# A change to a kernel

A Trainium2 kernel in Tile. Each change is traced through the code before it is run; then its result is given, and at the end why.

## The inputs

From the reference program:

~~~python
D_MODEL = 1024
BATCH = 1
SEQ = 1024
DEPTH = 1
HEAD_DIM = 64
W_FOX = (D_MODEL * 3 // 8) // HEAD_DIM * HEAD_DIM
N_HEADS_FOX = W_FOX // HEAD_DIM
CONV_CH = D_MODEL // 4
W_DIL = D_MODEL - W_FOX - CONV_CH
N_HEADS_DIL = W_DIL // HEAD_DIM
DILATION_PAIRS = ((128, 1), (512, 4), (2048, 16))
CONV_K = 31
FFN_CONV_K = 3
D_FF = ((8 * D_MODEL // 3 + 127) // 128) * 128
Q_BLOCK = 128
EPS = 1e-6
OFF_QA = 0
OFF_KA = OFF_QA + W_FOX
OFF_VA = OFF_KA + W_FOX
OFF_FA = OFF_VA + W_FOX
OFF_QB = OFF_FA + N_HEADS_FOX
OFF_KB = OFF_QB + W_DIL
OFF_VB = OFF_KB + W_DIL
OFF_GV = OFF_VB + W_DIL
OFF_GG = OFF_GV + CONV_CH
N_IN = OFF_GG + CONV_CH
kernel_name = 'hybrid_fox_dilated_conformer_convffn'
_first_inputs = setup_inputs
_narrow_inputs = setup_inputs
~~~

The reference program's inputs, by name, type and shape:

~~~text
x: float32 [1, 1024, 1024]
ln1_g: float32 [1, 1024]
w_in: float32 [1, 1024, 2822]
b_forget: float32 [1, 6]
g_out_fox: float32 [1, 384]
g_out_dil: float32 [1, 384]
conv_w: float32 [1, 31, 256]
conv_b: float32 [1, 256]
cnorm_g: float32 [1, 256]
cnorm_b: float32 [1, 256]
w_o: float32 [1, 1024, 1024]
ln2_g: float32 [1, 1024]
w_up: float32 [1, 1024, 5632]
ffn_conv_w: float32 [1, 3, 5632]
ffn_conv_b: float32 [1, 5632]
w_down: float32 [1, 2816, 1024]
g_final: float32 [1024]
~~~

## The kernel

This version passes the check below. Parts that the changes do not touch are left out, as marked.

~~~python
from itertools import chain
from contextlib import ExitStack, nullcontext
import concourse.bass as bass
import concourse.tile as tile
from concourse import mybir
from concourse._compat import with_exitstack
F32 = mybir.dt.float32
F32R = mybir.dt.float32r
BF16 = mybir.dt.bfloat16
AF = mybir.ActivationFunctionType
ALU = mybir.AluOpType
PSUM = bass.MemoryType.PSUM
P = 128
S = 1024
D = 1024
DT = D // P
NT = S // P
HALF = 512
NFOX = 6
NPAIR = 3
DFF = 2816
NFF = DFF // P
EPS = 1e-6
BIG = 1e30
WS = (2, 2, 0.6, 2, 0.6, 2, 0.6, 2)
WT = (1.4, 1.0, 1.8, 1.4, 1.4, 1.4, 2.2, 0.2)
TOTAL = sum(WS) + sum((n // 2 + 1) * w for n, w in enumerate(WT))
# ... lines 28 to 40 stand in the diff
C_FB = C_FW + 3 * 44
C_BF = C_FB + 44
N_PAR = C_BF + NFOX
@with_exitstack
def hybrid_trunk(ctx: ExitStack, tc: tile.TileContext, xT, par, win, wvf, wo, wup, wdn,
                 tri, ident, dtab, outT):
    nc = tc.nc
    V, A, G, T = nc.vector, nc.scalar, nc.gpsimd, nc.tensor
    cp = ctx.enter_context(tc.tile_pool(name="cp", bufs=1))
    wp = ctx.enter_context(tc.tile_pool(name="wp", bufs=4))
    ap_ = ctx.enter_context(tc.tile_pool(name="ap", bufs=16))
    dram = ctx.enter_context(tc.tile_pool(name="dram", bufs=1, space=bass.MemoryType.DRAM))
    A.preload_act_table_set("natural_log_exp_and_others")
    prm = cp.tile([P, N_PAR], F32, name="prm")
    onf = cp.tile([P, P], F32, name="onf")
    V.memset(onf, 1.0)
    epst = cp.tile([P, 1], F32, name="epst")
    V.memset(epst, EPS)
    def ln_exp_set():
        tc.keep_in_program_order(A.preload_act_table_set("natural_log_exp_and_others"))
    def col(c):
        return prm[:, c:c + 1]
    def act_tile(name, dt=F32R):
        return ap_.tile([P, S], dt, tag="act", name=name, bufs=16)
    def pair_tile(name, shape=None, dt=F32R):
        return ap_.tile(shape or [P, S], dt, tag="pair", name=name, bufs=8)
    def load_w(src, kt, name, hi_eng=None, lo_eng=None):
        with tc.high_priority():
            raw = wp.tile([P, 4, P], F32, tag="raw", name=f"raw_{name}", bufs=2)
            nc.sync.dma_start(raw[:, 0:kt, :], src)
            hi = wp.tile([P, 4, P], F32R, tag="wh", name=f"wh_{name}", bufs=3)
            lo = wp.tile([P, 4, P], F32R, tag="wl", name=f"wl_{name}", bufs=3)
            if hi_eng is G:
                G.tensor_scalar(hi[:, 0:kt], raw[:, 0:kt], 1.0, 0.0, op0=ALU.mult, op1=ALU.add)
            elif hi_eng is V:
                V.tensor_copy(hi[:, 0:kt], raw[:, 0:kt])
            else:
                A.copy(hi[:, 0:kt], raw[:, 0:kt])
            (lo_eng or G).tensor_sub(lo[:, 0:kt], raw[:, 0:kt], hi[:, 0:kt].bitcast(F32))
        return [(hi[:, j, :], lo[:, j, :]) for j in range(kt)]
    def load_chunk(src, kt, name, **kw):
        w = []
        for k0 in range(0, kt, 4):
            n = min(4, kt - k0)
            w += load_w(src[:, k0:k0 + n, :], n, f"{name}_{k0}", **kw)
        return w
    def mm3(ps, w, x, sl, first, last, **kw):
        wh, wl = w
        xh, xl = x
        T.matmul(ps, lhsT=wh, rhs=xh[:, sl], start=first, stop=False, **kw)
        T.matmul(ps, lhsT=wh, rhs=xl[:, sl], start=False, stop=False, **kw)
        T.matmul(ps, lhsT=wl, rhs=xh[:, sl], start=False, stop=last, **kw)
# ... lines 93 to 98 left out
        for _ in gen:
            pass
    def mm_all(ps, ws, xs, sl):
        drain(mm_gen(ps, ws, xs, sl))
    def colsum(ps, *srcs):
        for n, o in enumerate(srcs):
            T.matmul(ps, lhsT=onf, rhs=o, start=n == 0, stop=n == len(srcs) - 1)
    def rsqrt(out, ps, n_mean, v, t):
        A.activation(t, ps, AF.Ln, scale=1.0 / n_mean, bias=epst)
        V.tensor_scalar(v, ps, -0.5 / n_mean, -0.5 * EPS, op0=ALU.mult, op1=ALU.add)
        A.activation(out, t, AF.Exp, scale=-0.5)
        V.tensor_mul(t, out, out)
        V.tensor_mul(t, t, v)
        V.scalar_tensor_tensor(out, t, 1.5, out, op0=ALU.add, op1=ALU.mult)
    HS = [slice(0, HALF), slice(HALF, S)]
    xh_ = [[], []]
    def X(e, i, sl=slice(0, HALF)):
        return xh_[i][e // 2][:, e % 2, sl]
    YORD = (6, 7, 0, 1, 2, 3, 4, 5)
    with ExitStack() as cb_:
        bp = cb_.enter_context(tc.tile_pool(name="bp", bufs=1))
# ... lines 120 to 123 left out
        trf = bp.tile([P, P], F32, tag="tr", name="trf", bufs=1)
# ... lines 125 to 134 left out
            return ps1.tile([P, HALF], F32, tag="sc", name=name, bufs=5)
        def pt_ps(name):
            return ps1.tile([P, HALF], F32, tag="sc", name=name, bufs=5)
# ... lines 138 to 141 left out
        order = (12, 14, 13, 15)
        xs = []
        acc = bp.tile([P, S], F32, tag="cbA", name="xacc", bufs=1)
        wq = [[], []]
        gps = [[mm_ps("gv0a"), mm_ps("gv0b")], [s_ps("gg0a"), s_ps("gg0b")]]
        sq = None
        for k in range(DT):
# ... lines 149 to 167 left out
            else:
                if k % 2 == 1:
                    sq = bp.tile([P, 2, S], F32, tag="VS", name=f"sq{k}", bufs=3)
# ... lines 171 to 174 left out
        r1b = cp.tile([P, S], F32, tag="rb", name="r1b", bufs=1)
# ... lines 176 to 179 left out
        for r in range(2):
            for to in range(2):
                src, dst = slice(64 * r, 64 * r + 64), slice(64 * to, 64 * to + 64)
# ... lines 183 to 222 left out
        for g in range(4):
            raw = sp_tile(f"wvr{g}", [P, 2, 390])
# ... lines 225 to 231 left out
        VS = [bp.tile([P, NT, 4, 64], F32R, tag="VS", name=f"VS{p}", bufs=3) for p in range(NPAIR)]
        gate_mul(0)
        taps = conv_taps(0)
        for t in range(NT):
            ps = (s_ps if t % 2 else mm_ps)(f"vps{t}")
            sl = slice(P * t, P * t + P)
# ... lines 238 to 244 left out
            for p in range(NPAIR):
                src = vf[:, P * p:P * p + P].rearrange("p (h d) -> p h d", d=64)
# ... lines 247 to 251 left out
        def proj_q(pr, out):
# ... lines 253 to 255 left out
            for i in range(2):
                ps = mm_ps(f"qps{pr}_{i}")
                yield from mm_gen(ps, w, xs, HS[i])
                qs = bp.tile([P, HALF], F32, tag="ev", name=f"qs{pr}_{i}", bufs=2)
# ... lines 260 to 278 left out
        def proj_v(pr, out):
# ... lines 280 to 283 left out
            def turn_v(i, vs):
# ... lines 285 to 287 left out
                src = tp.rearrange("p (t h d) -> p t h d", t=4, d=64)
# ... lines 289 to 307 left out
        def attention(pr, a, bias, fox, y, ahead):
            (QH, QL), (KH, KL), VSp = a["Q"], a["K"], a["V"]
            steps = [(i, h) for i in range(NT // 2) for h in range(2)]
            ws, todo = {}, []
            den = [bp.tile([P, 8], F32, tag="den", name=f"den{pr}_{f}", bufs=3) for f in range(2)]
            def scores(qi):
                nk = P * (qi + 1)
                qsl = slice(P * qi, nk)
# ... lines 316 to 351 left out
                row = bp.tile([8, P], F32, tag="tr", name=f"row{pr}_{f}", bufs=1)
                A.copy(row, tp[0:8, 0:P])
                nc.sync.dma_start(rdd[pr][f], row)
            def divide(i):
                r = bp.tile([P, 256], F32, tag="rdb", name=f"rdb{pr}_{i}", bufs=1)
                for h in range(2):
                    n = 4 * h + 2 * (i % 2)
                    src = rdd[pr][i // 2][n:n + 2].rearrange("(o a) s -> o (a s)", o=1)
# ... lines 360 to 376 left out
            def values(i, h, m, av, phl):
                for kk in range(2):
                    kt = 2 * m + kk
                    vt = VSp[:, kt, 2 * h:2 * h + 2, :].rearrange("p f d -> p (f d)")
                    full = m < i or kk == 0
                    o = av[:, 0:256] if full else av[:, P:256]
                    r = slice(256 * kk, 256 * kk + 256 if full else 384)
                    T.matmul(o, lhsT=vt, rhs=phl[0][:, r], start=kt == 0, stop=False)
                    T.matmul(o, lhsT=vt, rhs=phl[1][:, r], start=False, stop=kt == 2 * i + 1)
            def finish(i, h, m, av, phl):
                values(i, h, m, av, phl)
                if m < i:
                    return
                ro = slice(64 * h, 64 * h + 64)
                rx = slice(64 - 64 * h, 128 - 64 * h)
                tmp = bp.tile([P, 256], F32, tag="yt", name=f"yt{pr}_{i}_{h}", bufs=1)
                with tc.high_priority():
                    A.copy(tmp[ro], av[rx])
                    V.tensor_add(y[ro, 256 * i:256 * i + 256], av[ro], tmp[ro])
                if (i % 2, h) == (1, 1):
                    todo.pop()()
                    divide(i)()
                    a.get("half", lambda i: None)(i // 2)
# ... lines 400 to 429 left out
        at = {pr: {} for pr in range(6)}
# ... lines 431 to 434 left out
        ab, z, t2, pl_ = small("lf_a"), small("lf_z"), small("lf_t"), small("lf_p")
        V.tensor_scalar(ab, fgv, -1.0, None, op0=ALU.mult)
        V.tensor_tensor(ab, ab, fgv, op=ALU.min)
        A.activation(z, ab, AF.Exp)
        V.tensor_scalar(t2, z, 2.0, None, op0=ALU.add)
# ... lines 440 to 445 left out
        V.scalar_tensor_tensor(pl_, pl_, 1.0, z, op0=ALU.add, op1=ALU.mult)
        V.tensor_scalar(ab, fgv, 0.0, None, op0=ALU.min)
# ... lines 448 to 466 left out
        def decay(h):
            t = cp.tile([P, S], F32, tag="rb2", name=f"cb{h}", bufs=1) if h % 2 else \
                bp.tile([P, S], F32, tag="cbA", name=f"cb{h}", bufs=1)
            src = st["cd"][:, h, :].rearrange("(o t) s -> o t s", o=1)
            nc.sync.dma_start(t.rearrange("p (t s) -> p t s", s=P), src.broadcast_to([P, NT, P]))
            return t
        def conv_norm(i):
            q, both = [], []
            def add():
                both.append(bp.tile([P, HALF], F32, tag="ev", name=f"cs{i}", bufs=2))
                G.tensor_add(both[0], yc[0][:, HS[i]], yc[1][:, HS[i]])
# ... lines 478 to 483 left out
            def squares():
                for c in range(2):
                    q.append(bp.tile([P, HALF], F32, tag="ph" if c else "pl", name=f"cq{i}{c}", bufs=2))
                    A.activation(q[c], yc[c][:, HS[i]], AF.Square)
                G.tensor_add(q[0], q[0], q[1])
            def scale():
                ps = pt_ps(f"cvar{i}")
                colsum(ps, q[0])
                rb = bp.tile([P, HALF], F32, tag="ev", name=f"crb{i}", bufs=2)
# ... lines 493 to 500 left out
        def group_norm(ys, i, name):
# ... lines 502 to 509 left out
            rb = bp.tile([P, HALF], F32, tag="ev", name=f"{name}r{i}", bufs=2)
# ... lines 511 to 515 left out
        def split(dst, src, g=None, halves=(0, 1)):
# ... lines 517 to 545 left out
        def after(gen, acts):
            for n, _ in enumerate(gen):
                yield
                if n in acts:
                    acts[n]()
# ... lines 551 to 554 left out
        def fill3():
            acc = cp.tile([P, S], F32, tag="rb2", name="rfacc", bufs=1)
# ... lines 557 to 562 left out
            def norm(i):
                ps = pt_ps(f"rfps{i}")
                colsum(ps, acc[:, HS[i]])
                rb = bp.tile([P, HALF], F32, tag="ev", name=f"rf{i}", bufs=2)
# ... lines 567 to 575 left out
        def last_fill():
            for part in range(2):
                for e in range(DT):
                    yield from out(e, 0, part)
                    if part:
                        acc = r2b_[0][:, HS[0]]
# ... lines 582 to 585 left out
                    elif e == 0:
                        r2b_.append(cp.tile([P, S], F32, tag="rb", name="r2b", bufs=1))
        drain(between(proj_q(0, at[0]), taps, 2))
        st["cd"] = decay_sums()
        at[0]["V"] = VS[0]
        drain(between(proj_k(0, at[0]), taps, 2))
        def start(pr):
            fox = pr < 3
            y = cp.tile([P, S], F32, tag="rb2", name="y4", bufs=1) if pr == 4 else y_tile(f"y{pr}")
            (yf if fox else yd).append(y)
            if fox:
                bias = [decay(2 * pr), decay(2 * pr + 1)]
            else:
# ... lines 599 to 601 left out
                bias = [st["tab"]] * 2
            def ahead():
                if pr < 5:
                    drain(fills[pr])
                    mains[pr + 1] = start(pr + 1)
                    for _ in range(AHEAD[1] if pr else 1):
                        yield next(mains[pr + 1])
# ... lines 609 to 634 left out
        ps = pt_ps("r2ps0")
        colsum(ps, r2b[:, HS[0]])
        half_rsqrt(r2b[:, HS[0]], ps, D, "r20")
        for e in range(2, DT):
            drain(out(e, 1, 0))
        y_last = [yhl[k][1] for k in YORD[4:8]]
    fp = ctx.enter_context(tc.tile_pool(name="fp", bufs=1, reuse_waits="tile"))
    ps2 = ctx.enter_context(tc.tile_pool(name="ps2", bufs=8, space=PSUM, reuse_waits="tile"))
    def bank(name):
        return ps2.tile([P, HALF], F32, tag="up", name=name, bufs=8)
    def cb_tile(name, shape=None, dt=F32):
        return fp.tile(shape or [P, 2, HALF], dt, tag="cb", name=name, bufs=12)
    def x_tile(name):
        return fp.tile([P, 2, HALF], F32, tag="x", name=name, bufs=4)
    def ur_tile(name, shape=None):
        return fp.tile(shape or [P, S], F32, tag="ur", name=name, bufs=2)
    ring = []
    START = "RwwwwRw"
    def raw_tile(name, shape=None):
        ring.append(START[len(ring)] if len(ring) < len(START) else ring[-7])
        if ring[-1] == "R":
            return wp.tile(shape or [P, 4, P], F32, tag="raw", name=name, bufs=2)
        return fp.tile(shape or [P, 4, P], F32, tag="rw2", name=name, bufs=5)
    tb = [x_tile(f"tb{k}") for k in range(4)]
    sq2 = ur_tile("sq2", [P, 2, HALF])
    r2vt = cp.tile([P, 2, HALF], F32, tag="rb2", name="r2vt", bufs=1)
    comb = {}
    def half_pair(name, pool, dt=F32):
        if pool == "a":
            return ap_.tile([P, 2, HALF], dt, tag="act", name=name, bufs=16)
        return cb_tile(name, None, dt)
    low = []
    def comb_low():
        if low:
            low.pop()()
    def comb_split(b, k, src):
        t = half_pair(f"{b}_{k}", place[b, k], F32R)
        A.copy(t[:, 0, :], src)
        comb_low()
        def f():
# ... lines 675 to 701 stand in the diff
    def wsplit(j, n, t, nk=4, eng=G, later=None):
        with tc.high_priority():
            wcount[0] += 1
            pool, tag, b = (fp, "x", 1) if wcount[0] % 4 == 0 else (wp, "", 3)
            hi = pool.tile([P, 4, P], F32R, tag=f"{tag}wh", name=f"wh{j}_{n}", bufs=b)[:, 0:nk]
            lo = pool.tile([P, 4, P], F32R, tag=f"{tag}wl", name=f"wl{j}_{n}", bufs=b)[:, 0:nk]
            A.copy(hi, t)
            f = lambda: eng.tensor_sub(lo, t, hi.bitcast(F32))
            if later is None:
                f()
# ... lines 712 to 722 stand in the diff
        pool = max(free, key=lambda p: free[p])
        assert free[pool] > 0
        free[pool] -= 1
        if pool == "a":
# ... lines 727 to 764 stand in the diff
        A.activation(cc, ur, AF.Identity, scale=col(wc + 2), bias=col(C_FB + NFF * v + j))
    def conv_tap(j, ur, cc, v, d):
        wc = C_FW + 3 * (NFF * v + j)
        V.scalar_tensor_tensor(cc[:, d:], ur[:, 0:S - d], col(wc + 2 - d), cc[:, d:],
                               op0=ALU.mult, op1=ALU.add)
    def cg_tile(j):
        return cp.tile([P, S], F32, tag="rb", name=f"cg{j}", bufs=1)
    def cv_tile(j):
# ... lines 773 to 780 stand in the diff
        b11, b12, b21, b22 = b1[:, 0], b1[:, 1], b2[:, 0], b2[:, 1]
        tiles = []
        def diffs():
            nc.sync.dma_start(td[p][:, 0, :], b11)
            nc.sync.dma_start(td[p][:, 5:7, :], b2)
            tiles.extend((x_tile(f"ta{p}"), x_tile(f"tb{p}")))
            ta, tb = tiles
            V.tensor_sub(ta[:, 1], b22, b12)
            V.tensor_sub(tb[:, 0], b12, b11)
        def sums():
            ta, tb = tiles
            V.tensor_add(ta[:, 0], ta[:, 1], b11)
# ... lines 793 to 811 stand in the diff
    ur, gated, tail = {}, {}, {}
    def after(j, n, new=None):
        urg, urv = ur[j]
        if n == 0:
            gated[j] = (new or cg_tile)(j), cv_tile(j)
        cg, cv = gated[j]
        if n == 0:
            conv_first(j, urv, cv, 1)
            conv_tap(j, urv, cv, 1, 1)
        elif n == 1:
            conv_first(j, urg, cg, 0)
            conv_tap(j, urv, cv, 1, 2)
        elif n == 2:
            conv_tap(j, urg, cg, 0, 1)
        elif n == 3:
            conv_tap(j, urg, cg, 0, 2)
        elif n == 4:
# ... lines 829 to 835 stand in the diff
            raw[j, b] = raw_tile(f"a{b}_{j}")
            nc.sync.dma_start(raw[j, b], src)
        def wsums(j, n):
            a11, a12, a21, a22 = (raw.get((j, b)) for b in (11, 12, 21, 22))
            if n == 1:
                raw[j, "s1"] = raw_tile(f"s1_{j}")
                V.tensor_add(raw[j, "s1"], a21, a22)
            elif n == 2:
                raw[j, "s2"] = raw_tile(f"s2_{j}")
                V.tensor_sub(raw[j, "s2"], raw[j, "s1"], a11)
            elif n == 3:
                V.tensor_sub(a21, a11, a21)
            else:
                raw[j, "s4"] = raw_tile(f"s4_{j}")
                V.tensor_sub(raw[j, "s4"], a12, raw[j, "s2"])
        SRC = {1: 11, 4: 22, 6: "s2", 7: 21, 5: "s1", 2: 12, 3: "s4"}
        def prep(g):
            j, n = FIRST + g // NP, SORD[g % NP]
            if j < n_last:
                hl[g] = wsplit(j, n, raw[j, SRC[n]], eng=G if (g - FRONT) % NP in (4, 5) else V)
        def evict(j, k):
            if k == 0:
                M[j, "u1"] = cp.tile([P, HALF], F32, tag="rb2", name=f"u1_{j}", bufs=1)
                A.copy(M[j, "u1"], M[j, "A"])
            elif k == 2:
                ur[j] = [None, ur_tile(f"urv{j}")]
                A.copy(ur[j][1][:, HS[0]], M[j, "A"])
            elif k == 3:
                h0 = ur[j][1][:, HS[0]]
                V.tensor_add(h0, M[j, 7], h0)
                V.tensor_sub(h0, h0, M[j, 4])
            elif k == 4:
                h1 = ur[j][1][:, HS[1]]
                A.copy(h1, M[j, "A"])
                V.tensor_add(h1, M[j, 7], h1)
            elif k == 5:
                ur[j][0] = ur_tile(f"urg{j}")
                V.tensor_add(ur[j][0][:, HS[0]], M[j, 2], M[j, "u1"])
            elif k == 6:
                A.copy(ur[j][0][:, HS[1]], M[j, "A"])
# ... lines 876 to 883 left out
        for g in range(FRONT):
# ... lines 885 to 887 left out
        for j in range(FIRST, n_last):
            nxt = j + 1 < n_last
            for k, n in enumerate(SORD):
                g = (j - FIRST) * NP + k
                if k == 0:
                    M[j, "A"] = bank(f"mA_{j}")
                elif n in (4, 7, 2):
                    M[j, n] = bank(f"m{n}_{j}")
                if n in (4, 7, 2):
                    prod(M[j, n], n, hl[g])
                else:
                    prod(M[j, "A"], n, hl[g], first=n == 1, skip_group_check=True)
                if k:
                    evict(j, k - 1)
                elif j > FIRST:
                    evict(j - 1, 6)
                if nxt and k == 0:
# ... lines 905 to 907 left out
                if nxt and k == 3:
                    wsums(j + 1, 1)
                if nxt and k == 4:
                    wsums(j + 1, 2)
                if nxt and k == 5:
                    load(j + 1, 12)
                    wsums(j + 1, 3)
                prep(g + FRONT)
                if k < 4:
                    after(j - 1, k + 1)
                if k >= 4 and tail.get(j - 1):
                    tail[j - 1].pop(0)()
                if k == 6:
# ... lines 921 to 958 stand in the diff
    acc2 = r2b[:, HS[1]]
    g1 = [half_pair(f"g1_{k}", "c") for k in range(4)]
    b11, b21 = [[tb[k][:, r, :] for k in range(4)] for r in range(2)]
    b12, b22 = [[g1[k][:, r, :] for k in range(4)] for r in range(2)]
    def slot_load(s):
        j, i, q = slots[s]
        src = wo[i][:, 4:8] if j == "o" else wup[j + NFF * (q % 2)][:, 4 * (q // 2):4 * (q // 2) + 4]
        raws[s] = raw_tile(f"d{s}")
        nc.sync.dma_start(raws[s], src)
    def slot_prep(s):
        ws_[s] = wsplit("s", s, raws.pop(s), eng=G if s < 11 else V, later=later)
    def slot_mm(s):
        j, i, q = slots[s]
        w = ws_.pop(s)
        if j == "o":
            ps_[s] = bank(f"o{i}")
            prod(ps_[s], 0, w, x=y_last)
        elif i == 0:
            ps_[j, q] = bank(f"p{j}_{q}")
            prod(ps_[j, q], 1 if q < 2 else 2, w, skip_group_check=True)
        else:
            if j == 3 and q < 2:
                ps_[j, q + 4] = bank(f"p{j}_{q + 4}")
            prod(ps_[j, q % 2 + (4 if j == 3 else 0)], 5 if q < 2 else 3, w,
                 first=j == 3 and q < 2, skip_group_check=True)
    def slot_evict(s):
        j, i, q = slots[s]
        gone.add(s)
        if j == "o":
            x = X(i, 1)
            V.tensor_add(x, ps_[s], x)
            A.activation(acc2 if i == 0 else r2vt[:, 1] if i == DT - 1 else sq2[:, i % 2], x, AF.Square)
# ... lines 991 to 993 left out
        if (i, q) == (0, 2):
            ur[j] = [ur_tile(f"ur{j}_{c}") for c in range(2)] if j != 1 else \
                [cp.tile([P, S], F32, tag="rb2", name="ur1g", bufs=1), cb_tile("ur1v", [P, S])]
        u = ur[j][q - 2][:, HS[i]]
        if i == 0 or j == 3:
            A.copy(u, ps_[j, q + 2 * i])
            later.append(lambda: V.tensor_add(u, ps_[j, q - 2], u))
            return 1
        A.copy(u, ps_[j, q - 2])
        return 0
    def scaled(dst, e, i):
        V.scalar_tensor_tensor(dst, X(e, i), col(C_LN2 + e), r2b[:, HS[i]], op0=ALU.mult, op1=ALU.mult)
    def jobs_():
        for r, b in enumerate((b11, b21)):
            for k in range(4):
                def f(r=r, b=b, k=k):
                    scaled(b[k], 4 * r + k, 0)
                    comb_split(("b11", "b21")[r], k, b[k])
# ... lines 1012 to 1019 left out
            def f(k=k):
                scaled(b12[k], k, 1)
                V.tensor_sub(b12[k], b12[k], b11[k])
                comb_split("t1", k, b12[k])
            yield 0, 3, f
        for k in range(4):
            def f(k=k):
                scaled(b22[k], 4 + k, 1)
                comb_split("b22", k, b22[k])
# ... lines 1029 to 1046 left out
        def conv_gate(j):
            cg = gated[j][0] = x_tile(f"cg{j}").rearrange("p i s -> p (i s)")
# ... lines 1049 to 1055 left out
        def conv_end(j):
            comb_low()
            cg, cv = gated[j]
# ... lines 1059 to 1078 left out
        for first, gens in ((0, [combos(0)]), (0, [combos(1)]), (21, [conv_value(0), combos(2)]),
# ... lines 1080 to 1083 left out
            while True:
                got = []
                def f(gen=gen, got=got):
                    got.append(next(gen, None))
                    return got[0]
                yield first, None, f
                if got[0] is None:
                    break
    def pro_steps():
        for n in range(5):
            next(pro)
            yield 1
    def spread():
        todo = jobs_()
        job = next(todo)
        for s in range(FRONT):
            slot_load(s)
        for s in range(FRONT):
            slot_prep(s)
            slot_load(s + FRONT)
        while later:
            later.pop(0)()
        units = 0
        def work(units):
            nonlocal job
            while units > 0 and job and job[0] <= s:
                u = job[2]()
                units -= (job[1] if job[1] is not None else u) or 0
                job = next(todo, None)
            return units
        for s in range(len(slots)):
# ... lines 1115 to 1118 left out
            if 3 <= s < 2 + DT - 1:
                V.tensor_add(acc2, acc2, sq2[:, (s - 2) % 2])
                units -= 1
            n = s + FRONT
            if n < len(slots):
                slot_prep(n)
                units -= n >= 11
                if n + FRONT < len(slots):
                    slot_load(n + FRONT)
            else:
                units = work(99)
                assert job is None
                next(pro)
            units = work(units)
            while later:
                later.pop(0)()
        assert job is None
        slot_evict(len(slots) - 1)
# ... lines 1137 to 1248 stand in the diff
    import concourse.bacc as bacc
    from concourse.bass_utils import run_bass_kernel_spmd
    def arr(a):
        return np.asarray(a, dtype=np.float32)
    def cols(v):
        return arr(v).reshape(-1, P).T
    def chunks(w):
        k, n = w.shape
        return np.ascontiguousarray(w.reshape(k // P, P, n // P, P).transpose(2, 1, 0, 3))
    wi = arr(w_in)[0]
    blocks = [wi[:, 0:384], wi[:, 384:768], wi[:, 1158:1542], wi[:, 1542:1926],
              wi[:, 2310:2566], wi[:, 2566:2822], wi[:, 1926:2310]]
    win = chunks(np.concatenate(blocks, axis=1))
    wvf = np.ascontiguousarray(wi[:, 768:1158].reshape(4, 2, P, 390).transpose(0, 2, 1, 3))
# ... lines 1263 to 1269 stand in the diff
        cols(conv_b), cols(cnorm_g), cols(cnorm_b),
        arr(conv_w)[0].T.reshape(2, P, 31).transpose(1, 0, 2).reshape(P, 62),
        arr(ffn_conv_w)[0].T.reshape(44, P, 3).transpose(1, 0, 2).reshape(P, 132),
        cols(ffn_conv_b),
        np.broadcast_to(arr(b_forget)[0], (P, NFOX)),
    ], axis=1)
    xT = np.ascontiguousarray(arr(x)[0].T.reshape(DT, P, S))
    idx = np.arange(P)
    tri = (idx[:, None] <= idx[None, :]).astype(np.float32)
    delta = (S - P) + idx[:, None] - np.arange(S)[None, :]
    mult = ((delta >= 0) & (delta <= 128)).astype(np.int64) \
        + ((delta >= 0) & (delta <= 512) & (delta % 4 == 0)) \
        + ((delta >= 0) & (delta <= 2048) & (delta % 16 == 0))
    dtab = np.where(mult > 0, -np.log(np.maximum(mult, 1)), BIG).astype(np.float32)
    ins = dict(xT=xT, par=np.ascontiguousarray(par), win=win, wvf=wvf, wo=wo, wup=wup, wdn=wdn,
               tri=tri, ident=np.eye(P, dtype=np.float32), dtab=dtab)
    nc = bacc.Bacc("TRN2", target_bir_lowering=False, num_devices=1)
    aps = {k: nc.dram_tensor(f"in_{k}", v.shape, F32, kind="ExternalInput").ap() for k, v in ins.items()}
    aps["outT"] = nc.dram_tensor("outT", (DT, P, S), F32, kind="ExternalOutput").ap()
# ... lines 1289 to 1291 left out
    return np.ascontiguousarray(r.results[0]["outT"].reshape(D, S).T).reshape(1, S, D)
~~~

## The check

Each version is built for the chip and then run in the instruction-level simulator with its race detector on. The run must end, and the outputs must be finite and agree with the reference within bounds. A version can fail by a data race, a semaphore race, a deadlock, NaN or inf, wrong values, a read of memory that it has not written, or a refusal by the build. The simulator fills memory that was never written with NaN and refuses most reads of bytes that still belong to an earlier tile. Tile gives a tile its slot at its first write; tiles of one tag take their slots in the order in which the code first writes them, while other ready work may be reordered; a deadlock over slots is found when the kernel is built.

## Change 1, to the kernel above

~~~diff
--- before.py
+++ after.py
@@ -28,13 +28,9 @@
 AHEAD = (3, 1, 1), 2
 F1 = (9, 12, 14, 18, 21, 23, 27, 30)
 F3 = (2, 4, 6, 14, 1, 6, 10)
-FE = (0, 6, 6, 5)
-ORD = (1, 6, 7, 5, 4, 2, 3)
-UORD = (1, 6, 5, 3, 2, 7, 4)
-PARTS = ((0, 1, 2), (3, 4, 5), (6, 7, 8))
+DORD = (1, 7, 6, 4, 2, 5, 3)
+PARTS = ((0, 1, 2, 3), (4, 5, 6, 7), (8, 9, 10))
 NPR = sum(len(g) for g in PARTS)
-LAST = 2 * NPR
-NL = NFF - LAST
 C_LN1, C_LN2, C_GF, C_GFOX, C_GDIL = 0, 8, 16, 24, 27
 C_CB, C_CNG, C_CNB, C_CW = 30, 32, 34, 36
 C_FW = C_CW + 62
@@ -675,27 +671,6 @@
             V.tensor_sub(t[:, 1, :], src, t[:, 0, :].bitcast(F32))
             comb[b, k] = t
         low.append(f)
-    def wsum(j, src=None, n=4):
-        if src is None:
-            src = {11: wup[j][:, 0:4], 12: wup[j][:, 4:8],
-                   21: wup[NFF + j][:, 0:4], 22: wup[NFF + j][:, 4:8]}
-        def tile_(name):
-            return raw_tile(f"{name}_{j}")[:, 0:n]
-        def block(b):
-            t = tile_(f"a{b}")
-            nc.sync.dma_start(t, src[b])
-            return t
-        with tc.high_priority():
-            a11, a21, a22 = block(11), block(21), block(22)
-            s1 = tile_("s1")
-            V.tensor_add(s1, a21, a22)
-            s2 = tile_("s2")
-            V.tensor_sub(s2, s1, a11)
-            V.tensor_sub(a21, a11, a21)
-            a12 = block(12)
-            s4 = tile_("s4")
-            V.tensor_sub(s4, a12, s2)
-        return {1: a11, 2: a12, 3: s4, 4: a22, 5: s1, 6: s2, 7: a21}
     PROD = {1: "b11", 2: "b21", 3: "b22", 4: "t4", 5: "t1", 6: "t2", 7: "t3"}
     FULL = slice(0, HALF)
     wcount = [0]
@@ -712,11 +687,11 @@
             else:
                 later.append(f)
         return [(hi[:, k, :], lo[:, k, :]) for k in range(nk)]
-    def prod(ps, n, w, x=None, first=True, **kw):
+    def prod(ps, n, w, x=None, first=True, sl=FULL, **kw):
         x = x or [comb[PROD[n], k] for k in range(4)]
         x = [(t[:, 0, :], t[:, 1, :]) for t in x]
         for k in range(len(w)):
-            mm3(ps, w[k], x[k], FULL, first and k == 0, k == len(w) - 1, **kw)
+            mm3(ps, w[k], x[k], sl, first and k == 0, k == len(w) - 1, **kw)
     free = {"a": 0, "c": 0}
     place = {(b, k): "c" if b in ("t2", "t3", "t4") else "a" for b in PROD.values() for k in range(4)}
     def slot_tile(name, shape, dt=F32):
@@ -727,38 +702,6 @@
             return ap_.tile(shape, dt, tag="act", name=name, bufs=16), pool
         return cb_tile(name, shape, dt), pool
     td = [dram.tile([P, 7, HALF], F32, tag=f"td{p}", name=f"td{p}") for p in range(NPR)]
-    hd = [dram.tile([P, S], F32, tag=f"hd{p}", name=f"hd{p}") for p in range(NL)]
-    def up(j, then):
-        ws = wsum(j)
-        urg, urv = ur_tile(f"urg{j}"), ur_tile(f"urv{j}")
-        sc = cp.tile([P, 2, HALF], F32, tag="rb2", name=f"sc{j}", bufs=1)
-        u1, u2 = sc[:, 0, :], sc[:, 1, :]
-        h0, h1, g0, g1 = urv[:, HS[0]], urv[:, HS[1]], urg[:, HS[0]], urg[:, HS[1]]
-        M = {}
-        rules = [
-            (1, (), lambda: A.copy(u1, M[1])),
-            (2, (0,), lambda: V.tensor_add(g0, M[2], u1)),
-            (6, (0,), lambda: V.tensor_add(u2, M[6], u1)),
-            (5, (2,), lambda: V.tensor_add(h1, M[5], u2)),
-            (3, (3,), lambda: V.tensor_add(g1, M[3], h1)),
-            (7, (2,), lambda: V.tensor_add(h0, M[7], u2)),
-            (5, (4, 5), lambda: V.tensor_add(h1, M[5], h0)),
-            (4, (6,), lambda: V.tensor_sub(h0, h0, M[4])),
-        ]
-        done = set()
-        def evict():
-            for n, (m, need, f) in enumerate(rules):
-                if n not in done and m in M and done.issuperset(need):
-                    f()
-                    done.add(n)
-        for n in UORD:
-            w = wsplit(j, n, ws[n])
-            M[n] = bank(f"m{n}_{j}")
-            prod(M[n], n, w)
-            evict()
-            then(n)
-        assert len(done) == len(rules)
-        return urg, urv
     cvs = {}
     def conv_first(j, ur, cc, v):
         wc = C_FW + 3 * (NFF * v + j)
@@ -773,8 +716,6 @@
         cvs[j] = x_tile(f"cv{j}")
         return cvs[j].rearrange("p i s -> p (i s)")
     def store(j):
-        if j >= LAST:
-            return [lambda: nc.sync.dma_start(hd[j - LAST], cvs[j].rearrange("p i s -> p (i s)"))]
         if j % 2 == 0:
             return []
         p, b1, b2 = j // 2, cvs.pop(j - 1), cvs.pop(j)
@@ -793,19 +734,9 @@
             nc.sync.dma_start(td[p][:, 1:3, :], ta)
         def rest():
             ta, tb = tiles
-            G.tensor_sub(tb[:, 1], ta[:, 0], b21)
+            G.tensor_sub(tb[:, 1], b21, ta[:, 0])
             nc.sync.dma_start(td[p][:, 3:5, :], tb)
         return [diffs, sums, rest]
-    def gate(j, urg, urv):
-        cg, cv = cg_tile(j), cv_tile(j)
-        for ur, cc, v in ((urg, cg, 0), (urv, cv, 1)):
-            conv_first(j, ur, cc, v)
-            for d in (1, 2):
-                conv_tap(j, ur, cc, v, d)
-        A.activation(cg, cg, AF.Silu)
-        V.tensor_mul(cv, cv, cg)
-        for f in store(j):
-            f()
     SORD = (1, 4, 6, 7, 5, 2, 3)
     FIRST, FRONT = 4, 3
     NP = len(SORD)
@@ -829,7 +760,7 @@
             A.activation(cg, cg, AF.Silu)
             V.tensor_mul(cv, cv, cg)
             tail[j] = store(j)
-    def pipeline(n_last):
+    def pipeline(n_last, hook):
         hl, M, raw = {}, {}, {}
         def load(j, b):
             src = {11: wup[j][:, 0:4], 12: wup[j][:, 4:8], 21: wup[NFF + j][:, 0:4], 22: wup[NFF + j][:, 4:8]}[b]
@@ -921,38 +852,101 @@
                     after(j, 0)
                     if nxt:
                         wsums(j + 1, 4)
-        evict(n_last - 1, 6)
-        for n in range(1, 5):
-            after(n_last - 1, n)
-        for f in tail[n_last - 1]:
-            f()
-    hc = {}
-    jobs = [(g, n, p) for g in range(len(PARTS)) for n in ORD for p in PARTS[g]]
-    loaded = {}
-    def feed():
-        while jobs and sum(free.values()):
-            g, n, p = jobs.pop(0)
-            i = ORD.index(n)
-            c = (i + 1) // 2
-            if (p, c) not in loaded:
-                t = loaded[p, c] = x_tile(f"tr{p}_{c}")
-                if c:
-                    nc.sync.dma_start(t, td[p][:, 2 * c - 1:2 * c + 1, :])
-                else:
-                    nc.sync.dma_start(t[:, 0], td[p][:, 0, :])
-            src = loaded[p, c][:, (i + 1) % 2 if c else 0]
-            t, pool = slot_tile(f"hc{p}_{n}", [P, 2, HALF], F32R)
-            hc[p, n] = t, pool
-            A.copy(t[:, 0, :], src)
-            (V if (i + p) % 3 else G).tensor_sub(t[:, 1, :], src, t[:, 0, :].bitcast(F32))
-    def release(n):
-        for k in range(4):
-            free[place[PROD[n], k]] += 1
-        feed()
+                if not nxt:
+                    hook(k)
+        ending.append(lambda: (evict(n_last - 1, 6), after(n_last - 1, 1)))
+        for n in (2, 3, 4):
+            ending.append(lambda n=n: after(n_last - 1, n))
+        for k in range(3):
+            ending.append(lambda: tail[n_last - 1].pop(0)())
+    TD = {1: 0, 6: 1, 7: 2, 5: 3, 4: 4, 2: 5, 3: 6}
+    WD = {1: (11,), 7: (21,), 6: (21, 22), 4: (22,), 2: (12,), 5: (11,), 3: (12,)}
+    NC = len(PARTS)
+    DS = [(1, m, c) for c in range(NC) for m in range(4)] + \
+        [(n, m, c) for n in DORD[1:] for m in range(4) for c in range(NC)]
+    PH = 4 * NC
+    hc, trs, raw_d, wd, keep, keeps = {}, {}, {}, {}, {}, []
+    ending, low_d = [], []
+    def tr_load(n, q):
+        pool = "u" if (n, q) in ((7, 2), (7, 3), (7, 5)) else "b" if (n, q) == (7, 4) else "x"
+        name = f"tr{n}_{q}"
+        t = ur_tile(name, [P, 2, HALF]) if pool == "u" else x_tile(name) if pool == "x" else \
+            cp.tile([P, 2, HALF], F32, tag="rb", name=name, bufs=1)
+        trs[n, q] = t
+        for r in range(2):
+            p = 2 * q + r
+            if p < NPR and (n, p) != (1, NPR - 1):
+                nc.sync.dma_start(t[:, r], td[p][:, TD[n], :])
+    def hc_make(n, p, eng):
+        src = cvs[2 * p][:, 0] if (n, p) == (1, NPR - 1) else trs[n, p // 2][:, p % 2]
+        t, pool = slot_tile(f"hc{p}_{n}", [P, 2, HALF], F32R)
+        hc[p, n] = t, pool
+        A.copy(t[:, 0, :], src)
+        low_d.append(lambda: eng.tensor_sub(t[:, 1, :], src, t[:, 0, :].bitcast(F32)))
+    def d_load(s):
+        if s >= len(DS):
+            return
+        n, m, c = DS[s]
+        k0, nk = PARTS[c][0], len(PARTS[c])
+        def block(t, b):
+            r, k = b // 10 - 1, k0 + NPR * (b % 10 - 1)
+            nc.sync.dma_start(t, wdn[m + 4 * r][:, k:k + nk])
+            return t
+        if n == 1:
+            if s % 2 == 0:
+                keeps.append(slot_tile(f"keep{s}", [P, 2, 4, P])[0])
+            keep[m, c] = block(keeps[-1][:, s % 2, 0:nk], 11)
+            raw_d[s] = [keep[m, c]]
+        else:
+            raw_d[s] = [block(raw_tile(f"e{b}_{s}")[:, 0:nk], b) for b in WD[n]]
+    def d_sum(s):
+        if s >= len(DS):
+            return
+        n, m, c = DS[s]
+        r, k = raw_d[s], keep[m, c]
+        if n == 7:
+            V.tensor_sub(r[0], k, r[0])
+        elif n == 6:
+            V.tensor_add(r[0], r[0], r[1])
+            V.tensor_sub(k, r[0], k)
+            raw_d[s] = [k]
+        elif n == 5:
+            V.tensor_add(r[0], r[0], k)
+        elif n == 3:
+            V.tensor_sub(r[0], r[0], k)
+    def d_split(s):
+        if s < len(DS):
+            n, m, c = DS[s]
+            wd[s] = wsplit(f"d{s}", n, raw_d.pop(s)[0], len(PARTS[c]), V, low_d)
+    def d_low():
+        while low_d:
+            low_d.pop(0)()
+    def ahead(s):
+        d_load(s + FRONT + 3)
+        d_sum(s + FRONT + 1)
+        d_split(s + FRONT)
+    def last_up(k):
+        for q in range(4):
+            free[place[PROD[SORD[k]], q]] += 1
+        if k < 5:
+            tr_load(1, k)
+        elif k == 6:
+            tr_load(7, 0)
+        if 0 < k < 6:
+            for p in (2 * k - 2, 2 * k - 1):
+                hc_make(1, p, G if p % 2 else V)
+        elif k == 6:
+            hc_make(1, NPR - 1, G)
+        s = k - NP
+        if s + FRONT + 3 >= 0:
+            d_load(s + FRONT + 3)
+        if s + FRONT >= 0:
+            d_split(s + FRONT)
+        d_low()
     HT = ((0, 0), (1, 0), (0, 1), (1, 1), (2, 0), (2, 1), (3, 0), (3, 1))
     slots = [("o", e, 0) for e in range(DT)] + [(j, i, q) for j, i in HT for q in range(4)]
     slots[18:22] = slots[20:22] + slots[18:20]
-    pro = pipeline(NFF - 1)
+    pro = pipeline(NFF, last_up)
     LATE = [slots.index(s) for s in ((3, 0, 2), (3, 0, 3))]
     later = []
     raws, ws_, ps_, gone = {}, {}, {}, set()
@@ -1137,112 +1131,124 @@
         later.pop(0)()
         after(FIRST - 1, 0)
         drain(pro)
+    def down():
+        bank_a = [bank(f"da{m}") for m in range(4)]
+        bank_b = [bank(f"db{m}") for m in range(4)]
+        def result(s):
+            n, m, c = DS[s]
+            if c < NC - 1:
+                return
+            ps = bank_a[m] if n in (1, 6, 5, 3) else bank_b[m]
+            x = X(m + (4 if n in (7, 6, 4, 5) else 0), 1 if n in (7, 5, 3) else 0)
+            V.tensor_add(x, ps, x)
+        extra = {}
+        def at(s, f):
+            extra.setdefault(s, []).append(f)
+        for s, f in enumerate(ending):
+            at(s, f)
+        at(4, ln_exp_set)
+        fin = {}
+        def square(i, e, first=False):
+            if first:
+                fin["acc", i] = ur_tile("facc0", [P, 2, HALF]) if i == 0 else \
+                    cp.tile([P, 2, HALF], F32, tag="rb2", name="facc1", bufs=1)
+            if "sq" not in fin:
+                fin["sq"] = cp.tile([P, 2, HALF], F32, tag="rb", name="fsq", bufs=1)
+            acc = fin["acc", i][:, 0]
+            sq = acc if first else fin["sq"][:, e % 2]
+            A.activation(sq, X(e, i), AF.Square)
+            if not first:
+                low_d.append(lambda: V.tensor_add(acc, acc, sq))
+        def norm0(k):
+            acc, rf = fin["acc", 0][:, 0], fin["acc", 0][:, 1]
+            if k == 0:
+                fin["t"] = ur_tile("ft", [P, 2, HALF])
+                colsum(bank_b[0], acc)
+            v, t = fin["t"][:, 0], fin["t"][:, 1]
+            if k == 1:
+                A.activation(t, bank_b[0], AF.Ln, scale=1.0 / D, bias=epst)
+                low_d.append(lambda: V.tensor_scalar(v, bank_b[0], -0.5 / D, -0.5 * EPS, op0=ALU.mult, op1=ALU.add))
+            elif k == 2:
+                A.activation(rf, t, AF.Exp, scale=-0.5)
+                low_d.append(lambda: V.tensor_mul(t, rf, rf))
+            elif k == 3:
+                V.tensor_mul(t, t, v)
+                V.scalar_tensor_tensor(rf, t, 1.5, rf, op0=ALU.add, op1=ALU.mult)
+        def send(e, i, sl=FULL):
+            c = HALF * i
+            nc.sync.dma_start(outT[e:e + 2, :, c + sl.start:c + sl.stop].rearrange("e p s -> p e s"),
+                              xh_[i][e // 2][:, :, sl])
+        def scale0(e):
+            V.scalar_tensor_tensor(X(e, 0), X(e, 0), col(C_GF + e), fin["acc", 0][:, 1],
+                                   op0=ALU.mult, op1=ALU.mult)
+            if e % 2:
+                send(e - 1, 0)
+        s2, s5, s3 = (PH * DORD.index(n) for n in (2, 5, 3))
+        for m in range(4):
+            at(s2 + 1 + m, lambda m=m: square(0, m + 4, m == 0))
+            at(s2 + NC * (m + 1) + 1, lambda m=m: square(0, m))
+            at(s3 + m, lambda m=m: square(1, m + 4, m == 0))
+            if m < 3:
+                at(s3 + NC * (m + 1) + 1, lambda m=m: square(1, m))
+        for k in range(4):
+            at(s5 + 3 + k, lambda k=k: norm0(k))
+        for e in range(DT):
+            at(s5 + 7 + e, lambda e=e: scale0(e))
+        hcs = {}
+        for i, n in enumerate(DORD[1:]):
+            for p in range(NPR):
+                s = PH * i + p + (i == 0)
+                hcs[s] = n, p
+                if p % 2 == 0 and (n, p) != (7, 0):
+                    at(s - 3, lambda n=n, p=p: tr_load(n, p // 2))
+        end = len(DS) - NC
+        for s in range(end):
+            n, m, c = DS[s]
+            ps = bank_a[m] if n in (1, 6, 5, 3) else bank_b[m]
+            prod(ps, n, wd.pop(s), x=[hc[p, n][0] for p in PARTS[c]],
+                 first=c == 0 and n in (1, 7, 2), skip_group_check=True)
+            if m == 3:
+                for p in PARTS[c]:
+                    free[hc[p, n][1]] += 1
+            if s:
+                result(s - 1)
+            for f in extra.pop(s, ()):
+                f()
+            ahead(s)
+            if s in hcs:
+                hn, p = hcs[s]
+                hc_make(hn, p, G if (p % 2 if hn == 4 else p % 3 == 2) else V)
+            d_low()
+        result(end - 1)
+        square(1, 2)
+        d_low()
+        for e in (4, 5, 6):
+            A.activation(X(e, 1), X(e, 1), AF.Identity, scale=col(C_GF + e))
+        acc, rf = fin["acc", 1][:, 0], fin["acc", 1][:, 1]
+        v, t = fin["t"][:, 0], fin["t"][:, 1]
+        sq = fin["sq"][:, 1]
+        qs = (slice(0, 256), slice(256, HALF))
+        ps, pf = bank_a[3], bank_b[1]
+        for q in qs:
+            for c in range(NC):
+                prod(ps[:, q], 3, wd[end + c], x=[hc[p, 3][0] for p in PARTS[c]], first=False, sl=q,
+                     skip_group_check=True)
+        for q in qs:
+            V.tensor_add(X(3, 1, q), ps[:, q], X(3, 1, q))
+            A.activation(sq[:, q], X(3, 1, q), AF.Square)
+            colsum(pf[:, q], acc[:, q], sq[:, q])
+            rsqrt(rf[:, q], pf[:, q], D, v[:, q], t[:, q])
+            for e in (4, 5, 7, 6, 0, 1, 2, 3):
+                if e in (4, 5, 6):
+                    G.tensor_mul(X(e, 1, q), X(e, 1, q), rf[:, q])
+                else:
+                    V.scalar_tensor_tensor(X(e, 1, q), X(e, 1, q), col(C_GF + e), rf[:, q],
+                                           op0=ALU.mult, op1=ALU.mult)
+            for e in (4, 0, 6, 2):
+                send(e, 1, q)
     with tc.manual_schedule(engines={nc.vector.engine, nc.scalar.engine, nc.gpsimd.engine}):
         spread()
-    ur_last = up(NFF - 1, release)
-    us_ = [cp.tile([P, 2, HALF], F32, tag="rb2", name="u2_0", bufs=1)]
-    for g, prs in enumerate(PARTS):
-        nk = len(prs)
-        k0 = 2 * prs[0]
-        for m in range(4):
-            ka, kb = slice(k0, k0 + nk), slice(k0 + nk, k0 + 2 * nk)
-            ws = wsum(f"d{g}_{m}", {11: wdn[m][:, ka], 12: wdn[m][:, kb],
-                                    21: wdn[m + 4][:, ka], 22: wdn[m + 4][:, kb]}, nk)
-            if (g, m) == (0, 1):
-                gate(NFF - 1, *ur_last)
-                ln_exp_set()
-                us_.append(ur_tile("u2_1", [P, 2, HALF]))
-            u2 = us_[m // 2][:, m % 2, :]
-            c11, c12, c21, c22 = [X(m + 4 * r, i) for r in range(2) for i in range(2)]
-            for n in ORD:
-                w = wsplit(f"d{g}_{m}", n, ws[n], nk)
-                ps = bank(f"d{n}_{g}_{m}")
-                prod(ps, n, w, x=[hc[p, n][0] for p in prs])
-                with tc.high_priority():
-                    if n == 1 and g == 0:
-                        A.copy(u2, ps)
-                    for c in {1: (c11, u2), 2: (c11,), 3: (c12,), 4: (), 5: (c12, c22), 6: (u2,), 7: (c21, c22)}[n]:
-                        if (n, g) != (1, 0) or c is not u2:
-                            V.tensor_add(c, ps, c)
-                    if n == 4:
-                        V.tensor_sub(c21, c21, ps)
-                if m == 3:
-                    for p in prs:
-                        free[hc[p, n][1]] += 1
-                    feed()
-            if g == len(PARTS) - 1:
-                for c in (c12, c21, c22):
-                    G.tensor_add(c, c, u2)
-    hlast = []
-    for j in range(NL):
-        raw = x_tile(f"hr{j}").rearrange("p i s -> p (i s)")
-        nc.sync.dma_start(raw, hd[j])
-        hh, hl = (slot_tile(f"h{n}{j}", [P, S], F32R)[0] for n in "hl")
-        hlast.append((hh, hl))
-        for h in HS:
-            A.copy(hh[:, h], raw[:, h])
-            V.tensor_sub(hl[:, h], raw[:, h], hh[:, h].bitcast(F32))
-    wl_ = []
-    for e in range(DT):
-        wt = slot_tile(f"wl{e}", [P, 2, 4, P], F32R)[0]
-        raw = raw_tile(f"rl{e}")[:, 0:NL]
-        nc.sync.dma_start(raw, wdn[e][:, LAST:NFF, :])
-        A.copy(wt[:, 0, 0:NL], raw)
-        V.tensor_sub(wt[:, 1, 0:NL], raw, wt[:, 0, 0:NL].bitcast(F32))
-        wl_.append([(wt[:, 0, k, :], wt[:, 1, k, :]) for k in range(NL)])
-    QW, QN = 256, S // 256
-    def half_of(q):
-        c = QW * q % HALF
-        return QW * q // HALF, slice(c, c + QW)
-    def finish(q, fa, sq):
-        qsl = slice(QW * q, QW * q + QW)
-        hsl = half_of(q)
-        ps = bank(f"fps{q}")
-        colsum(ps[:, 0:QW], fa[:, 0, :], *sq)
-        rf_ = fa[:, 1, :]
-        rsqrt(rf_, ps[:, 0:QW], D, fa[:, 2, :], fa[:, 3, :])
-        for g in range(2):
-            o = slot_tile(f"fo{q}_{g}", [P, 4, QW])[0]
-            for e4 in range(4):
-                x_ = X(4 * g + e4, *hsl)
-                if e4 < 3 - (g and q == QN - 1):
-                    V.scalar_tensor_tensor(o[:, e4, :], x_, col(C_GF + 4 * g + e4), rf_,
-                                           op0=ALU.mult, op1=ALU.mult)
-                else:
-                    G.tensor_mul(o[:, e4, :], x_, rf_)
-            nc.sync.dma_start(outT[4 * g:4 * g + 4, :, qsl].rearrange("e p s -> p e s"), o)
-    todo = None
-    free.update(a=12, c=8)
-    for q in range(QN):
-        qsl = slice(QW * q, QW * q + QW)
-        fa = slot_tile(f"fa{q}", [P, 4, QW])[0]
-        fs = slot_tile(f"fs{q}", [P, 4, QW])[0]
-        facc = fa[:, 0, :]
-        dl = []
-        for e in range(DT):
-            dl.append(bank(f"dl{q}_{e}"))
-            if q == 0:
-                for k in range(NL - 1):
-                    mm3(dl[e][:, 0:QW], wl_[e][k], hlast[k], qsl, k == 0, False)
-        for e in range(DT):
-            ps = dl[e][:, 0:QW]
-            for k in range(NL - 1 if q == 0 else 0, NL):
-                mm3(ps, wl_[e][k], hlast[k], qsl, k == 0, k == NL - 1)
-            x_ = X(e, *half_of(q))
-            with tc.high_priority() if q == QN - 1 else nullcontext():
-                V.tensor_add(x_, ps, x_)
-                sq = facc
-                if e > 0:
-                    sq = fs[:, e % 4, :]
-                A.activation(sq, x_, AF.Square)
-                if 0 < e < (DT - 1 if q == QN - 1 else DT):
-                    (V if q == QN - 1 and e > 5 else G).tensor_add(facc, facc, sq)
-            if e % 4 == 3 or (q, e) == (QN - 1, DT - 2):
-                A.activation(x_, x_, AF.Identity, scale=col(C_GF + e))
-            if e == FE[q] and todo is not None:
-                finish(*todo)
-        todo = (q, fa, [sq] if q == QN - 1 else [])
-    finish(*todo)
+        down()
 def kernel(x, ln1_g, w_in, b_forget, g_out_fox, g_out_dil, conv_w, conv_b, cnorm_g, cnorm_b,
            w_o, ln2_g, w_up, ffn_conv_w, ffn_conv_b, w_down, g_final):
     import numpy as np
@@ -1263,7 +1269,7 @@
     wo = np.ascontiguousarray(chunks(arr(w_o)[0])[:, :, [6, 7, 0, 1, 2, 3, 4, 5], :])
     wup = chunks(arr(w_up)[0])
     wdn = chunks(arr(w_down)[0])
-    order = [2 * p + r for g in PARTS for r in range(2) for p in g] + list(range(LAST, NFF))
+    order = [2 * p + r for r in range(2) for p in range(NPR)]
     wdn = np.ascontiguousarray(wdn[:, :, order, :])
     par = np.concatenate([
         cols(ln1_g), cols(ln2_g), cols(g_final), cols(g_out_fox), cols(g_out_dil),
~~~

### Trace

1. Hunks in order.
 - Constants: `DORD` replaces `ORD`/`UORD`; `PARTS` becomes 4, 4 and 3 pairs, so `NPR` = 11; `LAST` and `NL` go.
 - `wsum` is removed.
 - `prod` gains `sl`.
 - `hd` and `up` are removed.
 - `store` loses its `hd` branch; `rest` reverses its subtraction into `tb[:, 1]`.
 - `gate` is removed.
 - `pipeline(n_last, hook)` runs to `NFF`, calls `hook(k)` on the last j, and moves its ending into `ending`.
 - `feed`/`release` become `tr_load` (tags "x", "ur", "rb"), `hc_make` (tags "act", "cb"), `d_load`, `d_sum`, `d_split` and `last_up`.
 - The down projection moves into `down()`, with eight banks, under `manual_schedule`.
 - The host `order` of `wdn` changes.

2. Names first. Does anything still use `LAST`, `NL`, `wsum`, `hd`, `gate` or `release`? The printed code no longer does. `n_last` = 22 makes pair 10 = (cv20, cv21) go through `store(21)`, which fits `td` with 11 entries.

3. Does the algebra hold? `ta[:, 1]` = b22-b12, `tb[:, 0]` = b12-b11, `ta[:, 0]` = b22-b12+b11, and `tb[:, 1]` = b21-ta0 now. `TD` gives 1: b11, 6: ta0, 7: ta1, 5: tb0, 4: tb1, 2: b21, 3: b22. `d_sum` gives 7: a11-a21; 6: keep = a21+a22-a11; 5: a11+keep; 3: a12-keep.
 `bank_a` collects M1, +M6, +M5, +M3, and `bank_b` collects M7, +M4, then restarts at n = 2. Block c11 takes M1 and M2. Block c22 takes M7, then M1+M6+M5. Block c21 takes M1+M6, then M7+M4, where the reversed sign makes the addition right. Block c12 takes M1+M6+M5+M3. The products match.

4. Do the accumulation flags agree? `first=c == 0 and n in (1, 7, 2)` starts a bank at its first chunk only, and every later matmul carries no start. The Trainium skill's PSUM page says such a matmul adds where the written bit is set and that a start clears only that bank and its quadrants. Each bank holds one sum, over the full 512 columns, so no second group's bits are cleared. In the final halves `first=False` keeps adding. `colsum(pf[:, q], ...)` starts twice in `bank_b[1]`; the second start clears bits, not data, and the first half is complete by then.

5. Do the weight indices fit? `order` puts even j at 0..10 and odd j at 11..21. `block` reads `k0 + NPR * (b % 10 - 1)`; for c = 2, k0 = 8 and nk = 3 it reads 8..10 or 19..21. In range.

6. Does `slot_tile` run out? Frees arrive in `SORD` order: a4, c4, c4, c4, a4, a4, a4, so 28. `last_up` takes 11 hc tiles and 3 keep tiles, leaving 14. The first trip, k = 1, has 8 free and takes 3.
 In `down`, s = 0 takes a keep, s = 1 an hc, s = 2 both; s = 3 returns 4 (m = 3, c = 0), s = 7 returns 4, s = 11 returns 3. A middle trip, s = 20 (12+8), holds 6 keeps, 11 current and 9 next = 26, and s = 21 frees 4 before its `hc_make`. The assert holds.

7. "ur", two slots: urv21 and urg21. `ending[0]` (s = 0) runs `after(21, 1)`, the last read of urv21; `ending[2]` (s = 2) runs `after(21, 3)`, the last read of urg21. `tr_load(7, 2)` is at s = 2 and `tr_load(7, 3)` at s = 4, and each finds a slot whose readers stand earlier in the code. `tr_load(7, 4)` in "rb" at s = 6 follows cg21, last read at s = 3. `tr_load(7, 5)` at s = 8 follows tr7_2's readers at s = 5 and 6.

8. "x" has `bufs=4`. Up to the end of `pipeline`: cv20 is written from j = 20, k = 6. tr1_0 to tr1_4 are loaded at k = 0..4 and read at k = 1..5. cv21 comes from `after(21, 0)` at k = 6, then tr7_0 at `hook(6)`. Held on entering `down`: cv20, cv21, tr7_0, with one free. `hc_make(1, 10)` reads `cvs[20]` before `store(21)` pops it, so that name is present.

9. Does pair 10's `diffs` find two "x" slots? `for s, f in enumerate(ending): at(s, f)` places entries 0..3 at s = 0..3 and the three `tail` calls at s = 4, 5, 6. So `diffs` is at s = 4, and writes `ta` and then `tb`, two new "x" tiles.
 hc tiles of n = 7 stand at `s = PH * i + p + (i == 0)`, so p = 0, 1, 2, 3 at s = 1, 2, 3, 4. For p = 2, `at(s - 3, ...)` puts `tr_load(7, 1)` at s = 0. (7, 1) is in neither the "u" nor the "b" list, so tr7_1 takes the fourth "x" slot.

10. Order inside the trip s = 4: `prod`, `result`, then `for f in extra.pop(s, ())`, then `ahead(s)`, then `hc_make(7, 3, ...)`, then `d_low()`. At `diffs`, cv20 is still needed (`V.tensor_add(ta[:, 0], ta[:, 1], b11)` at s = 5), and cv21 is needed by `rest` at s = 6. tr7_0's last readers were at s = 2, so its slot goes to `ta`.
 The fourth slot holds tr7_1, whose half r = 1 is read only by `hc_make(7, 3)`: `A.copy`, and `eng.tensor_sub` through `low_d`. With p = 3, `p % 3 == 2` is false, so the engine is V.

11. Can that read move ahead? `V.tensor_sub(tb[:, 0], b12, b11)` waits for tr7_1's slot. The release of tr7_1 waits for the `V.tensor_sub` of hc7_3, which stands later on V. `down()` runs under `tc.manual_schedule(engines={nc.vector.engine, ...})`, whose name and use with hand-placed work mean V follows the written order. Nothing else gives back an "x" slot: cv20 and cv21 are read by work after this same instruction. First writes in one tag keep code order, and tr7_1 precedes `tb`, so tr7_1 cannot yield. The cycle is closed on one engine.

12. Remaining places, briefly. `G.tensor_mul` in the tail works on SBUF only, and PSUM reads are on V and A. `square` and `norm0` allocate facc0 and ft in "ur" after tr7_3 and tr7_5 are done. Left-out lines of `pipeline` (876-887, 905-907) are not guessed at; the printed x-tag writers suffice.

13. Weighing: algebra, flags and the act/cb count agree. The one fault is the "x" tag at s = 4: five tiles (cv20, cv21, tr7_1, ta10, tb10) on four slots, with the fifth's write ahead of the fourth's last read on V. It holds on every schedule that respects the written order on V, and would be met when the kernel is built. The forecast is a deadlock over slots; the remaining doubt is whether the manual schedule lets V pass the blocked write.

Verdict before the run: it deadlocks (chance of passing: 10 in 100).

### Result

The version deadlocked.

~~~text
DeadlockException: Deadlock detected!
Tile e21_19_9977 (needed by I-9978, InstDMACopy from kernel.py::893) is waiting for a slot of tag 'raw' of pool 'wp' (bufs=2); all of that tag's slots are held by e21_12_9822, e21_14_9863.
Tile e21_20_9996 (needed by I-9997, InstDMACopy from kernel.py::893) is waiting for a slot of tag 'rw2' of pool 'fp' (bufs=5); all of that tag's slots are held by e21_13_9843, e21_15_9886, e21_16_9906, e21_17_9929, e21_18_9952.
Tile tb10_9767 (needed by I-9769, InstTensorTensor from kernel.py::730) is waiting for a slot of tag 'x' of pool 'fp' (bufs=4); all of that tag's slots are held by cv20_9450, cv21_9638, ta10_9766, tr7_1_9675.
Tile whd11_1_9866 (needed by I-9868, InstTensorCopy from kernel.py::683) is waiting for a slot of tag 'wh' of pool 'wp' (bufs=3); all of that tag's slots are held by whd10_1_9845, whd7_1_9776, whd8_1_9798.
If the tiles on a line above must be live at the same time, raise bufs= for their tag or give some of them another tag.
  line 1295, in kernel: with tile.TileContext(nc) as tc:
~~~

## Trying a fix

Steps 9 to 11 found it: tb10 waits for tag 'x' behind cv20, cv21, ta10 and tr7_1; V writes tb10 in `diffs` at s = 4, before tr7_1's last reader. A repair must put that reader first. Delaying the three `tail` calls needs no further slot.

~~~diff
--- before.py
+++ after.py
@@ -1146,5 +1146,5 @@
             extra.setdefault(s, []).append(f)
         for s, f in enumerate(ending):
-            at(s, f)
+            at(s + (s > 3), f)
         at(4, ln_exp_set)
         fin = {}
~~~

The calls move to s = 5, 6 and 7. tr7_1 is last read in `d_low()` at s = 4, so `tb10` gets its slot. `sums` at s = 6 still stores before `tr_load(7, 5)` at s = 8, and the next "x" tile, tr6_0, comes at s = 9, after `rest`. The raw, wh and bank waits look like consequences. A second fault could still hide in the long tail behind this one, but the recount finds none. Chance of passing: 82 in 100.

The patched version passed the check.

The run confirms that delaying `diffs`, `sums` and `rest` by one trip cures the fault, and the check meets no second one; nothing was run on a chip. The try says "A repair must put that reader first", but another slot for `tb10` would also break the wait. The patch gives up only the earlier places of these three calls at s = 4, 5 and 6. The try also speaks of bank waits, but besides tag 'x' the message lists waits for tags 'raw', 'rw2' and 'wh' only, and none for a bank (tag "up").

## Why change 1 failed

The rule is that a tile's first write needs a free slot, so, when all slots are held, the reader that frees one must not wait for that write, whether through the order on one engine, as here, or through waits between engines. It comes from `bufs=4`, from the order in which the code writes tiles of one tag, and from the written order on V that the manual schedule keeps.

Before the change, `for f in tail[n_last - 1]:` ran every store left over from the pipeline before `up` and `feed` loaded any `tr` tile, and the value tiles from `LAST` on went to `hd` without a `ta` or `tb`.

On a chip. The build stops while the instructions are being ordered, so no program exists and nothing reaches a chip.

The trace in hindsight. Steps 9 to 11 decided it, and they hold. Step 6 holds in its middle trip too: "9 next = 26, and s = 21 frees 4 before its `hc_make`". n = 6 starts at `PH * i` = 12, so after s = 20 `hc_make` has run for s = 12 to 20, nine tiles; hc7 tiles of chunk 0 are freed when m = 3, at s = 12+9 = 21, and s = 20 holds 6+11+9 = 26 of 28. Step 11 took the written order on V from the name `manual_schedule`; the deadlock supports that. Step 12 left lines 876-887 and 905-907 open; the patched version passed with them unchanged, which does not show what they hold.

To carry over. When a change places new tiles of a shared tag in a hand-ordered stream, list the live tiles of that tag at each first write, and check that a slot is free or that its remaining readers do not wait for that write, on the same engine or through another.
